# A change to a kernel

A Trainium2 kernel in raw Bass. Each change is traced through the code before it is run; then its result is given, and at the end why.

## The inputs

From the reference program:

~~~python
D_MODEL = 1024
BATCH = 1
SEQ = 256
DEPTH = 2
CHUNK = 64
EPS = 1e-6
CONV_CH = D_MODEL // 2
CONV_WIDTH = 31
GLA_HEADS = 4
GLA_DK = D_MODEL // 16
GLA_DV = D_MODEL // 8
GLA_GATE_RANK = 16
GLA_GATE_TAU = 16.0
FOX_HEADS = 16
FOX_HD = D_MODEL // FOX_HEADS
Q_BLOCK = 128
PEER_HEADS = 8
PEER_NKEYS = 128
PEER_N = PEER_NKEYS * PEER_NKEYS
PEER_QDIM = 256
PEER_TOPK = 16
PEER_TOKEN_BLOCK = 128
EVEN_IN = 2 * CONV_CH + 2 * GLA_HEADS * GLA_DK + 2 * GLA_HEADS * GLA_DV + GLA_GATE_RANK
ODD_IN = 3 * FOX_HEADS * FOX_HD + FOX_HEADS
DEPTH_2 = 1
N_Q_HEADS = 8
N_KV_HEADS = 2
HEAD_DIM = 64
Q_GROUP = N_Q_HEADS // N_KV_HEADS
ATT_WIDTH = N_Q_HEADS * HEAD_DIM
KV_WIDTH = N_KV_HEADS * HEAD_DIM
WINDOW = 128
ATT_BLOCK = 128
SGU_WIDTH = D_MODEL // 2
SGU_GROUPS = 8
SGU_GROUP_DIM = SGU_WIDTH // SGU_GROUPS
SGU_CHUNK = 128
N_BRANCHES = 2
IN_WIDTH = ATT_WIDTH + 2 * KV_WIDTH + 2 * SGU_WIDTH + N_BRANCHES * D_MODEL
D_FF = 256 * ((8 * D_MODEL // 3 + 255) // 256)
def setup_inputs(seed=0):
    out = dict(first_inputs(seed))
    for name, value in second_inputs(seed + 1).items():
        if name != "x":
            out[name + "_2"] = value
    return out
def setup_inputs(seed=0):
    import zlib
    import numpy as np
    out = dict(_drawn_inputs(seed))
    spreads = {}
    factors = {'ev_conv_ln_b': 4.533,
     'ev_gate_b': 2.918,
     'od_q_norm_g': 4.445,
     'od_k_norm_g': 4.658,
     'ffn_norm': 3.79,
     'q_norm_2': 8.0,
     'k_norm_2': 8.0,
     'sinks_2': 115.264,
     'sgu_norm_2': 5.371,
     'conv_b_2': 4.786,
     'b_s_2': 3.157,
     'ffn_norm_2': 2.836}
    for name, (base, spread) in spreads.items():
        noise = np.random.default_rng([zlib.crc32(name.encode()), seed]).standard_normal(out[name].shape)
        drawn = base * np.exp(spread * noise) if base else spread * noise
        out[name] = jnp.asarray(drawn.astype(out[name].dtype))
    for name, factor in factors.items():
        out[name] = (out[name] * factor).astype(out[name].dtype)
    return out
~~~

## The kernel

This version passes the check below. Parts that the changes do not touch are left out, as marked.

~~~python
from contextlib import ExitStack
import numpy as np
import concourse.bass as bass
from concourse import mybir
F32 = mybir.dt.float32
F32R = mybir.dt.float32r
BF16 = mybir.dt.bfloat16
F16 = mybir.dt.float16
I32 = mybir.dt.int32
U16 = mybir.dt.uint16
U32 = mybir.dt.uint32
ALU = mybir.AluOpType
ACT = mybir.ActivationFunctionType
AX = mybir.AxisListType
P = 128
T = 256
TB = T // P
D = 1024
KC = D // P
# ... lines 20 to 22 left out
RING = 3
BODY = 6
# ... lines 25 to 35 left out
FH, HD = 16, 64
PH, NK, TOPK = 8, 128, 16
NEG_BIG = -3.0e38
QH, KVH, GROUP = 8, 2, 4
SG, SGD = 8, 64
# ... lines 41 to 47 stand in the diff
    ctx = ExitStack()
    with ctx:
        def sb(name, shape, dt=F32):
# ... lines 51 to 53 left out
        bank = [ctx.enter_context(nc.psum_tensor(f"bank{i}", [P, 512], F32)) for i in range(8)]
# ... lines 55 to 61 left out
        one = sb("one", [P, 1])
# ... lines 63 to 67 left out
        qk_gain = sb("qk_gain", [P, 4])
# ... lines 69 to 102 left out
        def b3(ap, n):
            return ap.rearrange("p (a b) -> p a b", a=n)
        xv, sqv = b3(xT[:, :], KC), b3(sq, KC)
        x_both = b3(x_parts[:, :], KC)
        xh, xl = x_both[:, :, 0:T], x_both[:, :, T:2 * T]
# ... lines 108 to 138 left out
        o_qk, o_sq = carve(16 * T), carve(16 * T)
        o_n = o_sq
        o_v = carve(TB * D)
        o_z = [carve(T) for _ in range(6)]
        fx_tab = carve(FH * 3 * P)
# ... lines 144 to 146 left out
        fx_y = carve(TB * D)
# ... lines 148 to 153 left out
        s_qk, s_sq, s_n = carve(6 * T), carve(6 * T), carve(6 * T)
# ... lines 155 to 184 left out
        rows_dram = nc.dram_tensor("rows_dram", (FH, T), F32).ap()
        names = """gains_loaded ev_raw ev_squares ev_turned ev_tokens ev_blank ev_tables_loaded tables_loaded keys_loaded od_tables_loaded sb_tables_loaded stored
# ... lines 187 to 198 left out
            sb_sq sb_sum sb_log sb_root sb_qk_ready sgu_mean sgu_log gate_open sgu_root sgu_v_ready sgu_w_ready
# ... lines 200 to 202 left out
        x_quarter = [sem(f"x_quarter{i}") for i in range(4)]
        POOL, DVE, WHOLE = range(3)
        HALF = NK // 2
# ... lines 206 to 213 stand in the diff
                ("sb_in_c", "sb_in", 24, POOL), ("sb_ab", "sb_ab", 8, POOL), ("sb_out", "sb_out", 8, POOL),
                ("up", "up", 4, (POOL, DVE)), ("up_b", "up", 2 * FC - 4, DVE), ("down", "down", FC, DVE)]
        starts, maker = {}, []
        for name, _, count, who in RUNS:
            starts[name] = len(maker)
            maker += [who[j % 2] if isinstance(who, tuple) else who for j in range(count)]
# ... lines 220 to 228 left out
        def unit_bank(u):
            return bank[u % UNITS]
# ... lines 231 to 245 left out
        def _(sp):
            def load(src, k):
                dst = ring[:, k % RING, :]
                sp.dma_start(b3(dst, 2) if len(src.shape) == 3 else dst, src).then_inc(slot_loaded[k % RING], 16)
            def stream(name, array, count):
                k0, at = starts[name], 0
# ... lines 252 to 257 stand in the diff
                    return a[array][j]
                while (array, at) in loaded:
                    at += 1
                loaded.update((array, at + j) for j in range(count))
                done = 0
                while done < min(RING, count):
                    if k0 + done >= RING:
                        sp.wait_ge(*low_bits(k0 + done - RING))
                    load(piece(at + done), k0 + done)
                    if k0 + done == 0:
# ... lines 268 to 274 stand in the diff
                            sp.wait_ge(*low_bits(k0 + j, i))
                            load(a[array][bass.ds(i * BODY + (at + done + j), 1)].rearrange("o p n -> (o p) n"), k0 + done + j)
                    done += BODY * loops
                for j in range(done, count):
# ... lines 279 to 301 left out
        def _(pool):
# ... lines 303 to 324 left out
            def low(k, i=0, w=0):
                pool.wait_ge(g["w_hi_done"], i * BODY + highs_up_to(k))
                pool.tensor_tensor(w_lo[:, k % RING, :], ring[:, k % RING, :], w_hi[:, k % RING, :].bitcast(F32),
                                   ALU.subtract).then_inc(g["lo_pool"], 1)
# ... lines 329 to 338 left out
            def lows(name, first, end):
                k0 = starts[name] + first
                loops = (end - first) // BODY
                if loops > 1:
                    with pool.Fori(0, loops) as i:
                        for j in range(BODY):
                            if maker[k0 + j] == POOL:
                                low(k0 + j, i)
                else:
                    loops = 0
                for j in range(BODY * loops, end - first):
                    if maker[k0 + j] == POOL:
                        low(k0 + j)
            pool.memset(e_at, 0.0).then_inc(g["ev_blank"], 1)
            for layer in range(2):
                lows(f"wq{layer}", 0, 16)
                pool.wait_ge(g["x_lo_done"], (4, 16)[layer])
# ... lines 356 to 364 left out
                            quadruple(layer, groups * half + 3 + q, i)
                    for m in range(3 + 3 * loops, groups):
                        quadruple(layer, groups * half + m)
# ... lines 368 to 374 stand in the diff
                        step(pool.affine_select(out=tab[:, :, dst], in_=tab[:, :, src], compare_op=ALU.is_ge, fill=-1e30,
# ... lines 376 to 381 stand in the diff
                    lows("sb_in", 0, RING)
                    pool.wait_ge(g["x_ready"], 4 * 4)
# ... lines 384 to 406 left out
        def _(act):
# ... lines 408 to 410 left out
            def high(k, i=0):
# ... lines 412 to 415 left out
                if last >= 0:
                    act.wait_ge(g["pieces_used"], i * BODY + (last + 1))
                A(w_hi[:, k % RING, :], ring[:, k % RING, :], ACT.Copy).then_inc(g["w_hi_done"], 1)
            def highs(to):
                while nh[0] < min(to, total_pieces):
                    if maker[nh[0]] != WHOLE:
                        high(nh[0])
                    nh[0] += 1
            def split(src, ready):
                if n[0]:
                    act.wait_ge(g["pieces_used"], n[0])
                for j in range(4):
                    ready(j)
                    A(xh[:, 2 * j:2 * j + 2, :], b3(src[:, j * 512:(j + 1) * 512], 2), ACT.Copy).then_inc(g["x_hi_done"], 1)
            def raw_norm(k, each, units):
                def square(j):
                    act.wait_ge(g["x_ready"], 4 * (k - 1) + j + 1)
                    A(sq[:, j * 512:(j + 1) * 512], xT[:, j * 512:(j + 1) * 512], ACT.Square).then_inc(g["norm_squared"], 1)
                def raw(j):
# ... lines 435 to 441 left out
                act.wait_ge(g["pieces_used"], n[0])
# ... lines 443 to 454 left out
                A(bank[4][:, T:2 * T], rr, ACT.Copy).then_inc(g["root_spread"], 1)
# ... lines 456 to 458 left out
                for j in range(4):
# ... lines 460 to 462 left out
                    else:
                        act.wait_ge(g["pieces_used"], n[0])
                    A(xh[:, 2 * j:2 * j + 2, :], b3(h32[:, j * 512:(j + 1) * 512], 2), ACT.Copy).then_inc(g["x_hi_done"], 1)
                highs(n[0] + 2)
                if k != G_FFN2:
                    act.wait_ge(g["units_out"], u[0])
            def roots(pairs, count, log, done, value, sums_ready=None):
                for k, (dst, sums) in enumerate(pairs):
                    if sums_ready:
                        act.wait_ge(g[sums_ready], value + k + 1)
                    A(dst, sums, ACT.Ln, bias=eps[:, 0:1], scale=1.0 / count).then_inc(g[log], 1)
                if sums_ready:
                    highs(n[0] + 3)
                for k, (dst, _) in enumerate(pairs):
                    act.wait_ge(g[log], value + k + 1)
                    A(dst, dst, ACT.Exp, scale=-0.5).then_inc(g[done], 1)
            def unit(outs, func=ACT.Copy, pieces=2, scale=1.0, view=None):
                n[0] += pieces
                highs(n[0] + 2)
                act.wait_ge(g["pieces_used"], n[0])
                src = unit_bank(u[0])[:, 0:pieces * T]
                if view:
                    src = view(src)
                A(outs, src, func, scale=scale).then_inc(g["units_out"], 1)
                u[0] += 1
            def token_major(dst, width, j):
                return dst.rearrange("p (b n) -> p b n", b=TB)[:, :, j * T:(j + 1) * T]
            def unit_loop(units, dst_of, func=ACT.Copy):
                loops = units // UNITS
                highs(n[0] + 2)
                if func != ACT.Copy:
                    nc.scalar.preload_act_table(func)
                if loops:
                    with act.Fori(0, loops) as i:
                        for q in range(UNITS):
                            for j in range(2):
                                high(n[0] + 2 * q + 2 + j, i)
                            act.wait_ge(g["pieces_used"], i * BODY + (n[0] + 2 * q + 2))
                            A(dst_of(i, q), unit_bank(u[0] + q)[:, :], func).then_inc(g["units_out"], 1)
                n[0] += BODY * loops
                nh[0] += BODY * loops
                u[0] += UNITS * loops
                for q in range(units % UNITS):
                    unit(dst_of(loops, q), func)
# ... lines 507 to 596 left out
            def experts(layer):
                raw_norm(1 + 2 * layer, layer == 1, 8)
                for s in range(8):
                    act.wait_ge(g["key_scored"], 8 * layer + s + 1)
                    A(sco[:, s * 512:(s + 1) * 512], bank[4 + s % 4][:, :], ACT.Copy).then_inc(g["scores_out"], 1)
                def gelu(s, i=0):
                    act.wait_ge(g["summed"], i * BODY + (NK * layer + 2 * s + 2))
                    v = big[:, bass.ds(i * BODY * T + s * 512, 512)]
                    A(v, v, ACT.Gelu).then_inc(g["units_out"], 1)
                def second_half(p, i=0):
                    act.wait_ge(g["pieces_used"], i * BODY + (of_u[layer] + p + 1))
                    A(half_at(p), expert_bank(p)[:, T:2 * T],
                      ACT.Copy).then_inc(g["copied"], 1)
# ... lines 610 to 645 left out
                def v_chunk(k, i=0):
                    A(xh[:, (first_v + k) % RING, :], big[:, bass.ds(i * BODY * T + k * T, T)], ACT.Copy).then_inc(g["ax_hi"], 1)
# ... lines 648 to 671 left out
            def attention(p, filler):
                def exps(h):
                    S, PR, sm = p["s"][h % 2], p["p"][h % 2], p["small"][:, (h % 2) * 8:(h % 2) * 8 + 8]
                    act.wait_ge(g["at_masked"], p["base"] + h + 1)
                    A(PR[:, 0:P], S[:, 0:P], ACT.Exp, bias=sm[:, 0:1], accum_out=sm[:, 2:3])
                    A(PR[:, P:3 * P], S[:, P:3 * P], ACT.Exp, bias=sm[:, 1:2], accum_out=sm[:, 3:4])
                    last = A(sm[:, 4:6], sm[:, 0:2], ACT.Exp, bias=sinks[:, h:h + 1])
                    last.then_inc(g["at_exped"], 1)
                exps(0)
                for h in range(p["heads"]):
# ... lines 682 to 688 left out
                    A(p["pt"][h % 2], bank[6][:, 0:3 * P], ACT.Copy).then_inc(g["at_pt"], 1)
                    if h % 2:
                        act.wait_ge(g["at_mixed"], c + 1)
                        A(p["y"][:, h // 2, :], bank[7][:, 0:T], ACT.Copy).then_inc(g["at_y"], 1)
            def fox():
                def exps(h):
                    S, PR, top = fx_s[h % 4], fx_p[h % 4], fx_max[:, (h % 4) * 2:(h % 4) * 2 + 2]
                    act.wait_ge(g["fox_masked"], h + 1)
                    A(PR[:, 0:P], S[:, 0:P], ACT.Exp, bias=top[:, 0:1], scale=-1.0, accum_out=fox_sum(fx_sum, h, 0))
                    A(PR[:, P:3 * P], S[:, P:3 * P], ACT.Exp, bias=top[:, 1:2], scale=-1.0,
                      accum_out=fox_sum(fx_sum, h, 1)).then_inc(g["fox_exped"], 1)
                def turned_out(h):
                    act.wait_ge(g["fox_turned"], h + 1)
                    A(fx_pt[h % 4], bank[h % 4][:, 0:3 * P], ACT.Copy).then_inc(g["fox_pt_act"], 1)
                def high_half(half):
                    for j in range(2):
# ... lines 705 to 744 stand in the diff
            raw_norm(G_MIX2, False, 3)
            unit(s_v, pieces=1)
            act.wait_ge(g["units_out"], u[0])
            for s in range(3):
                A(s_sq[:, s * 512:(s + 1) * 512], s_qk[:, s * 512:(s + 1) * 512], ACT.Square).then_inc(g["sb_sq"], 1)
# ... lines 750 to 768 left out
            act.wait_ge(g["units_out"], u[0])
# ... lines 770 to 779 left out
            def half_out(m, j, i=0):
                act.wait_ge(g["pieces_used"], i * BODY + (n[0] + 2 * m + j + 1))
                if m >= 5:
                    act.wait_ge(g["ff_in"], i * BODY + (2 * (m - 5) + j + 1))
                A(f_half[(2 * m + j) % BODY], bank[f_bank[m % 3][j]][:, T:2 * T], ACT.Copy).then_inc(g["ff_half"], 1)
            def last_tap(m, i=0):
                if m < 2:
                    act.wait_ge(g["units_out"], u[0] + m + 1)
# ... lines 788 to 819 left out
            def down_chunk(k, i=0):
                A(xh[:, (first_down + k) % RING, :], f_act[:, bass.ds(i * BODY * T + k * T, T)], ACT.Copy).then_inc(g["ax_hi"], 1)
# ... lines 822 to 848 left out
        def _(dve):
# ... lines 850 to 857 left out
            xs, ax = [0], [0]
            def low_pair(src, j):
                dve.wait_ge(g["x_hi_done"], 4 * xs[0] + j + 1)
                c = slice(2 * j, 2 * j + 2)
                V.tensor_tensor(xl[:, c, :], b3(src, KC)[:, c, :], xh[:, c, :].bitcast(F32), ALU.subtract).then_inc(g["x_lo_done"], 1)
# ... lines 863 to 866 left out
            def low(k, i=0):
                dve.wait_ge(g["w_hi_done"], i * BODY + highs_up_to(k))
                V.tensor_tensor(w_lo[:, k % RING, :], ring[:, k % RING, :], w_hi[:, k % RING, :].bitcast(F32),
                                ALU.subtract).then_inc(g["lo_dve"], 1)
# ... lines 871 to 980 left out
            V.tensor_tensor(e_glr, unit_bank(0)[:, 0:T], rr, ALU.mult).then_inc(g["units_out"], 1)
# ... lines 982 to 1148 left out
            def top16(vals, idx, src, groups, width, every, keep_up):
                done = [0]
# ... lines 1151 to 1170 left out
            def experts(layer):
# ... lines 1172 to 1175 left out
                def keep_up(to=None):
                    to = added[0] + 1 if to is None else to
# ... lines 1178 to 1189 left out
                for tb in range(TB):
# ... lines 1191 to 1223 left out
                    V.tensor_tensor(slot3[:, (2 * TB + tb) * P:(2 * TB + tb + 1) * P].rearrange("p (h k) -> p h k", h=PH),
                                    cvv, cvv[:, :, 0:1].to_broadcast([P, PH, 16]), ALU.subtract).then_inc(g["gate_shifted"], 1)
# ... lines 1226 to 1282 left out
                with dve.Fori(0, groups // 3) as i:
                    for q in range(3):
# ... lines 1285 to 1287 left out
                        if q == 0:
                            dve.wait_ge(g["units_out"], u[0] - 32)
# ... lines 1290 to 1302 left out
                src = lambda k, i: big[:, bass.ds(i * BODY * T + k * T, T)]
# ... lines 1304 to 1311 left out
                dve.wait_ge(g["units_out"], u[0])
# ... lines 1313 to 1321 left out
                low(k0 + HALF - 1)
                chunk(k0, HALF - 1, src)
                ax[0] += HALF
                accumulated(f"v{layer}b", HALF, lambda k, i: src(HALF + k, i))
# ... lines 1326 to 1332 stand in the diff
                step(V.tensor_scalar(o_z[3], o_z[0], 0.0, None, ALU.min))
                settle()
                dve.wait_ge(g["od_z_log"], 1)
                step(V.tensor_tensor(o_z[4], o_z[2], o_z[3], ALU.subtract))
                settle()
                step(V.memset(o_z[0], 1.0))
                settle()
                V.tensor_tensor_scan(o_z[5], o_z[0], o_z[4], 0.0, ALU.mult, ALU.add).then_inc(g["od_bias_ready"], 1)
            def fox():
                def mask(h):
                    S, top = fx_s[h % 4], fx_max[:, (h % 4) * 2:(h % 4) * 2 + 2]
                    tab = fx_tab[:, h * 3 * P:(h + 1) * 3 * P]
                    dve.wait_ge(g["fox_score"], h + 1)
                    for b, cols in enumerate((slice(0, P), slice(P, 3 * P))):
                        last = V.tensor_tensor_reduce(S[:, cols], bank[h % 4][:, cols], tab[:, cols], -1.0, -NEG_BIG,
                                                      ALU.add, ALU.min, top[:, b:b + 1])
                    last.then_inc(g["fox_masked"], 1)
                def turned_out(h):
                    dve.wait_ge(g["fox_turned"], h + 1)
                    V.tensor_copy(fx_pt[h % 4], bank[h % 4][:, 0:3 * P]).then_inc(g["fox_pt_dve"], 1)
                def scale_half(half):
                    dve.wait_ge(g["fox_mixed"], 8 * half + 8)
# ... lines 1355 to 1364 stand in the diff
                        c = slice(2 * j, 2 * j + 2)
# ... lines 1366 to 1387 stand in the diff
                    if h < p["heads"]:
                        c = p["base"] + h
                        S, sm = p["s"][h % 2], p["small"][:, (h % 2) * 8:(h % 2) * 8 + 8]
# ... lines 1391 to 1396 left out
                        first = V.tensor_reduce(sm[:, 0:1], S[:, 0:P], AX.X, ALU.max, negate=True)
# ... lines 1398 to 1412 left out
            o_out = lambda s: b3(o_qk[:, s * 512:(s + 1) * 512], 2)
            raw_norm(G_OD, False, [("low", 2), ("low", 3), ("root", 0), ("h", 0), (o_out, 0), ("low", 4), ("low", 5), (o_out, 1), ("low", 6),
                                   ("split", 0), ("split", 1), ("split", 2), ("split", 3), (o_out, 2)])
# ... lines 1416 to 1426 stand in the diff
            n[0] += 25
            residual(8, True)
            experts(1)
            s_out = lambda s: b3(s_qk[:, s * 512:(s + 1) * 512], 2)
            raw_norm(G_MIX2, False, [("low", 3), ("root", 0), ("h", 0), (s_out, 0), ("low", 4), ("low", 5), (s_out, 1),
# ... lines 1432 to 1434 left out
            dve.wait_ge(g["units_out"], u[0] + 6)
            for tb in range(TB):
                v = s_gv[:, tb * 512:(tb + 1) * 512]
# ... lines 1438 to 1444 stand in the diff
                V.scalar_tensor_tensor(s_vn[:, tb * 512:(tb + 1) * 512], s_gv[:, tb * 512:(tb + 1) * 512],
                                       s_small[:, 6 + tb:7 + tb], s_norm, ALU.mult, ALU.mult).then_inc(g["sgu_v_ready"], 1)
# ... lines 1447 to 1453 left out
            dve.wait_ge(g["units_out"], u[0] + 8)
# ... lines 1455 to 1458 left out
            dve.wait_ge(g["units_out"], u[0])
            n[0] += 31
            gates = s_gate.rearrange("p (b c t) -> p b c t", b=2, c=KC)
            for c in range(KC):
                dve.wait_ge(g["pieces_used"], n[0] + c + 1)
# ... lines 1464 to 1545 left out
        def _(pe):
# ... lines 1547 to 1551 left out
            def raw_units(k, each, units):
# ... lines 1553 to 1559 left out
                def released(dst, w, ready):
                    hi, lo, low_ready = w
                    low_ready()
                    for c in range(KC):
                        rows = slice(c * P, (c + 1) * P)
# ... lines 1565 to 1572 left out
                for s in range(units):
# ... lines 1574 to 1577 left out
                    if u[0] >= UNITS:
                        pe.wait_ge(g["units_out"], u[0] - UNITS + 1)
                    for j in range(2):
# ... lines 1581 to 1583 left out
                        else:
                            last = features(dst, w, (wait("raw_hi"), wait("raw_lo")) if s == j == 0 else None)
                        last.then_inc(g["pieces_used"], 1)
# ... lines 1587 to 1590 left out
            xs, ax, sums = [0], [0], [0]
# ... lines 1592 to 1595 left out
            def weights_in_turn(at, i):
                k = n[0] + at
                pe.wait_ge(g["w_hi_done"], i * BODY + highs_up_to(k))
                return w_hi[:, k % RING, :], w_lo[:, k % RING, :], lambda: pe.wait_ge(*low_bits(k, i))
            def next_split():
                base = 4 * xs[0]
                xs[0] += 1
                def wait(half):
                    return lambda c: None if c % 2 else pe.wait_ge(g[half], base + c // 2 + 1)
                return wait("x_hi_done"), wait("x_lo_done")
            def features(dst, w, ready=None):
                hi, lo, low_ready = w
                rows = [slice(c * P, (c + 1) * P) for c in range(KC)]
                if ready:
                    low_ready()
                for c in range(KC):
                    if ready:
                        ready[0](c)
                    mm(dst, hi[:, rows[c]], xh[:, c, :], start=(c == 0), stop=False)
                    if ready:
                        mm(dst, lo[:, rows[c]], xh[:, c, :], start=False, stop=False)
                    else:
                        mm(dst, hi[:, rows[c]], xl[:, c, :], start=False, stop=False)
                if not ready:
                    low_ready()
                for c in range(KC):
                    if ready:
                        ready[1](c)
                        last = mm(dst, hi[:, rows[c]], xl[:, c, :], start=False, stop=(c == KC - 1))
                    else:
                        last = mm(dst, lo[:, rows[c]], xh[:, c, :], start=False, stop=(c == KC - 1))
                return last
            def tokens(dst, w, ready=None):
                hi, lo, low_ready = w
                low_ready()
                for b in range(TB):
                    for c in range(KC):
                        rows, t = slice(c * P, (c + 1) * P), slice(b * P, (b + 1) * P)
                        mm(dst[:, t], xh[:, c, t], hi[:, rows], start=(c == 0), stop=False)
# ... lines 1635 to 1647 stand in the diff
                            mm(dst, xh[:, 4 * j + c, t], hi[:, cols], start=first, stop=False, skip_group_check=True)
# ... lines 1649 to 1655 stand in the diff
                    last.then_inc(g["pieces_used"], 1)
                n[0] += 2
                u[0] += 1
            def unit(make, pieces=2, at=0, q=0, i=0, ready=None):
                if u[0] + q >= UNITS:
                    pe.wait_ge(g["units_out"], i * UNITS + (u[0] + q - UNITS + 1))
                for j in range(pieces):
                    w = weights_in_turn(at + j, i)
                    make(unit_bank(u[0] + q)[:, j * T:(j + 1) * T], w, ready if j == 0 else None).then_inc(g["pieces_used"], 1)
            def one_unit(make, pieces=2, ready=None):
                unit(make, pieces, ready=ready)
                n[0] += pieces
                u[0] += 1
            def unit_loop(units):
                loops = units // UNITS
                if loops:
                    with pe.Fori(0, loops) as i:
                        for q in range(UNITS):
                            unit(features, 2, 2 * q, q, i)
                n[0] += BODY * loops
                u[0] += UNITS * loops
                for q in range(units % UNITS):
                    one_unit(features)
            def wide(dst, k, i=0, ready=None, freeing=False):
                pe.wait_ge(g["w_hi_done"], i * BODY + highs_up_to(k))
                hi, lo = w_hi[:, k % RING, :], w_lo[:, k % RING, :]
                rows = [slice(c * P, (c + 1) * P) for c in range(KC)]
# ... lines 1683 to 1706 left out
                last.then_inc(g["pieces_used"], 1)
# ... lines 1708 to 1721 left out
            def add_to_stream():
                ready = next_split()
                for j in range(8):
                    w = weights_in_turn(0, 0)
                    features(bank[4 + j // 2][:, (j % 2) * T:(j % 2 + 1) * T], w, ready if j == 0 else None).then_inc(g["pieces_used"], 1)
                    n[0] += 1
            def clear_banks():
                any_finite = ident[:, :].bitcast(BF16)
                for j in range(4):
                    for half in range(2):
                        mm(bank[4 + j][:, half * T:(half + 1) * T], zeros[:, :], any_finite, start=(half == 0), stop=False,
                           skip_group_check=True)
            def accumulate(count, spread=None, final=True, peeled=0):
                def piece(at, i=0, final=False):
                    hi, lo = weights(at, i)
# ... lines 1737 to 1745 left out
                    last.then_inc(g["pieces_used"], 1)
# ... lines 1747 to 1813 left out
            def level(at, lv):
# ... lines 1815 to 1822 left out
                for f in range(2):
                    for b in range(TB):
                        for r in range(2):
                            rows = slice(64 * r, 64 * r + 64)
# ... lines 1827 to 1861 left out
            for c, dst in ((0, bank[7][:, 0:256]), (2, bank[7][:, 256:512]), (1, bank[6][:, 0:256])):
                for h in range(GH):
                    rows = slice(64 * (c % 2), 64 * (c % 2) + 64)
# ... lines 1865 to 1873 left out
            def outputs(r):
                rows = slice(64 * r, 64 * r + 64)
# ... lines 1876 to 1894 left out
            for j in range(8):
# ... lines 1896 to 1908 left out
                last.then_inc(g["pieces_used"], 1)
# ... lines 1910 to 1921 left out
            def experts(layer):
                raw_units(1 + 2 * layer, layer == 1, 8)
                pe.wait_ge(g["units_out"], u[0])
# ... lines 1925 to 1933 left out
                ready = next_split()
# ... lines 1935 to 1980 left out
            def attention(p, filler):
                def score(h):
                    c = p["base"] + h
                    rows = slice(64 * (h % 2), 64 * (h % 2) + 64)
# ... lines 1985 to 2011 left out
                    mm(dst, p["v"](0, h), PT[:, 0:T], start=True, stop=False)
                    mm(dst[:, P:T], p["v"](1, h), PT[:, T:3 * P], start=False, stop=True).then_inc(g["at_mixed"], 1)
# ... lines 2014 to 2020 stand in the diff
                    for lo, b, keys in ((0, 0, P), (P, 1, 2 * P)):
                        for h in (2 * j, 2 * j + 1):
                            at = 64 * (h % 2)
                            last = mm(bank[h % 4][:, lo:lo + keys], qk[at:at + 64, j, b * P:(b + 1) * P],
                                      qk[at:at + 64, 8 + j, 0:keys], start=True, stop=True)
                            if b:
                                last.then_inc(g["fox_score"], 1)
# ... lines 2028 to 2032 left out
                def mix(h):
                    pe.wait_ge(g["fox_pt_dve" if h % 2 else "fox_pt_act"], h // 2 + 1)
                    PT, cols = fx_pt[h % 4], slice((h % 8) * HD, (h % 8 + 1) * HD)
                    y = [bank[4 + 2 * (h // 8) + b][:, cols] for b in range(TB)]
                    v = [o_v[:, b * D + h * HD:b * D + h * HD + HD] for b in range(TB)]
                    mm(y[0], PT[:, 0:P], v[0], start=True, stop=True)
# ... lines 2039 to 2086 stand in the diff
            pe.wait_ge(g["units_out"], u[0] - UNITS + 1)
            pe.wait_ge(g["h_ready"], KC * G_MIX2)
            for b in range(TB):
                for c in range(KC):
                    last = mm(unit_bank(u[0])[:, b * P:(b + 1) * P], b3(h32, KC)[:, c, b * P:(b + 1) * P],
                              ring[:, n[0] % RING, c * P:(c + 1) * P], start=(c == 0), stop=(c == KC - 1))
            last.then_inc(g["pieces_used"], 1)
            n[0] += 1
            u[0] += 1
            ready = next_split()
            for c in range(KC):
                ready[0](c)
                ready[1](c)
            for s in range(2):
                token_unit()
            for s in range(2):
# ... lines 2103 to 2109 stand in the diff
            pe.wait_ge(g["sb_qk_ready"], 3)
            for gr in range(SG):
                for b in range(TB):
# ... lines 2113 to 2118 left out
            pe.wait_ge(g["units_out"], u[0])
            ready = next_split()
            for c in range(KC):
                if c >= 4:
                    pe.wait_ge(g["merged_out"], c - 3)
                hi, lo = weights(0, 0)
                for half in range(2):
                    for k in range(4 * half, 4 * half + 4):
# ... lines 2127 to 2129 left out
                        dst, rows = bank[c % 4][:, half * T:(half + 1) * T], slice(k * P, (k + 1) * P)
# ... lines 2131 to 2133 left out
                last.then_inc(g["pieces_used"], 1)
# ... lines 2135 to 2138 left out
            def up_unit(m, at, i=0, ready=None):
                for j in range(2):
                    if m >= 5:
                        pe.wait_ge(g["ff_in"], i * BODY + (2 * (m - 5) + j + 1))
                    elif m >= 3:
                        pe.wait_ge(g["units_out"], u[0])
                    wide(bank[f_bank[m % 3][j]], n[0] + at + j, i, None if j else ready, (m, j) == (FC - 1, 1))
            ready = next_split()
# ... lines 2147 to 2161 left out
def columns(w, order=None):
# ... lines 2163 to 2172 left out
def layout(i):
# ... lines 2174 to 2203 left out
    o["qk_gain"] = np.stack([np.tile(np.asarray(v)[0], 2) for v in
# ... lines 2205 to 2216 left out
    both = np.arange(2 * FC).reshape(2, FC).T.reshape(-1)
# ... lines 2218 to 2234 left out
~~~

## The check

Each version is built for the chip and then run in the instruction-level simulator with its race detector on. The run must end, and the outputs must be finite and agree with the reference within bounds. A version can fail by a data race, a semaphore race, a deadlock, NaN or inf, wrong values, a read of memory that it has not written, or a refusal by the build. The simulator fills memory that was never written with NaN and refuses most reads of bytes that still belong to an earlier tile.

## Change 1, to the kernel above

~~~diff
--- before.py
+++ after.py
@@ -41,7 +41,9 @@
 D_FF = 2816
 FC = D_FF // P
 FAR = 1e33
-SUM_GROUPS = [(0, 1, 2), (3, 4, 5), (6, 7), ()]
+SUM_ORDER = (0, 4, 1, 5, 2, 6, 3, 7)
+SUM_GROUPS = [(0, 1, 2), (3, 4, 5), (6, 7)]
+OD_ORDER = tuple(range(6)) + (16,) + tuple(range(6, 16)) + tuple(range(17, 25))
 G_EV, G_PEER0, G_OD, G_PEER1, G_MIX2, G_FFN2 = range(6)
 NORMS = 6
 def build(nc, a, out):
@@ -206,8 +208,8 @@
         RUNS = [("ev_in", "ev_in", 21, WHOLE), ("ev_out", "ev_out", 8, WHOLE),
                 ("wq0", "wq0", 16, POOL), ("u0", "u0", HALF, POOL), ("u0b", "u0", HALF, DVE),
                 ("v0", "v0", HALF, DVE), ("v0b", "v0", HALF, DVE),
-                ("od_in", "od_in", 2, POOL), ("od_in_b", "od_in", 12, DVE),
-                ("od_in_c", "od_in", 11, POOL), ("od_out", "od_out", 8, POOL),
+                ("od_in", "od_in", 2, POOL), ("od_in_b", "od_in", 15, DVE),
+                ("od_in_c", "od_in", 8, POOL), ("od_out", "od_out", 8, POOL),
                 ("wq1", "wq1", 16, POOL), ("u1", "u1", HALF, POOL), ("u1b", "u1", HALF, DVE),
                 ("v1", "v1", HALF, DVE), ("v1b", "v1", HALF, DVE),
                 ("sb_in", "sb_in", 3, POOL), ("sb_in_b", "sb_in", 3, DVE), ("sb_in_v", "sb_in", 1, WHOLE),
@@ -252,6 +254,8 @@
                 def piece(j):
                     if array == "ev_in":
                         return a[array][EV_ORDER[j]]
+                    if array == "od_in":
+                        return a[array][OD_ORDER[j]]
                     if array == "ev_out":
                         half, pair = 1 - j // 4, 2 * (j % 4)
                         return a[array][pair:pair + 2, :, half * 512:(half + 1) * 512].rearrange("o p n -> p o n")
@@ -268,7 +272,7 @@
                         for j in range(4):
                             sp.dma_start(xT[:, j * 512:(j + 1) * 512], a["x"][:, j * 512:(j + 1) * 512]).then_inc(x_quarter[j], 16)
                     done += 1
-                loops = (count - done) // BODY if not array.startswith("ev_") else 0
+                loops = (count - done) // BODY if not array.startswith("ev_") and array != "od_in" else 0
                 if loops:
                     with sp.Fori(0, loops) as i:
                         for j in range(BODY):
@@ -368,7 +372,6 @@
                 if layer == 0:
                     lows("od_in", 0, 2)
                     pool.wait_ge(g["x_ready"], 4 * 2)
-                    lows("od_in_c", 0, 11)
                     pool.wait_ge(g["fox_rows_spread"], 16)
                     tab = fx_tab.rearrange("p (h c t) -> p h c t", h=FH, c=3)
                     for dst, src in ((0, 1), (2, 2)):
@@ -376,6 +379,7 @@
                                                 base=0, pattern=[[0, FH], [-1, P]], channel_multiplier=1))
                     settle()
                     pool.memset(neg_row[:, 0:1], 0.0).then_inc(g["fox_table_ready"], 1)
+                    lows("od_in_c", 0, 8)
                     pool.wait_ge(g["od_qk_ready"], 8)
                     lows("od_out", 0, 8)
                 else:
@@ -705,40 +709,54 @@
                         act.wait_ge(g["fox_back"], 2 * half + j + 1)
                         c = slice(4 * half + 2 * j, 4 * half + 2 * j + 2)
                         A(xh[:, c, :], b3(bank[(4, 0)[half] + j][:, :], 2), ACT.Copy).then_inc(g["x_hi_done"], 1)
+                roots([(o_n[:, s * 512:(s + 1) * 512], bank[6 + k][:, :]) for k, s in enumerate(SUM_ORDER[6:])], HD,
+                      "od_log", "od_root", 6, "od_sum")
+                for h in range(4):
+                    exps(h)
+                n[0] += 2
                 act.wait_ge(g["pieces_used"], n[0])
+                A(token_major(o_v, D, 3), b3(bank[4][:, :], TB), ACT.Copy).then_inc(g["units_out"], 1)
+                u[0] += 1
                 for j in range(FH // 2):
-                    exps(2 * j)
-                    if j:
-                        turned_out(2 * j - 2)
-                    exps(2 * j + 1)
-                turned_out(FH - 2)
-                high_half(0)
+                    turned_out(2 * j)
+                    if j + 2 < FH // 2:
+                        exps(2 * j + 4)
+                        exps(2 * j + 5)
+                    if 1 <= j <= RING:
+                        highs(n[0] + j)
+                    if j == 6:
+                        high_half(0)
                 high_half(1)
             experts(0)
             raw_norm(G_OD, False, 3)
-            unit_loop(5, lambda i, q: o_qk[:, bass.ds(i * 1536 + (3 * 512 + q * 512), 512)])
             unit(o_z[0], pieces=1)
+            def o_unit(s):
+                unit(o_qk[:, s * 512:(s + 1) * 512])
+            o_unit(3)
             act.wait_ge(g["od_z_in"], 1)
             A(o_z[1], o_z[0], ACT.Abs).then_inc(g["act_step"], 1)
             act.wait_ge(g["act_step"], 3)
             A(o_z[1], o_z[1], ACT.Exp, scale=-1.0).then_inc(g["act_step"], 1)
             act.wait_ge(g["act_step"], 4)
             A(o_z[2], o_z[1], ACT.Ln, bias=1.0).then_inc(g["od_z_log"], 1)
+            o_unit(4)
+            act.wait_ge(g["od_bias_ready"], 1)
+            act.dma_start(rows_dram, o_z[5][0:FH, :]).then_inc(g["fox_rows_out"], 16)
+            o_unit(5)
+            act.wait_ge(g["fox_rows_out"], 16)
+            act.dma_start(fx_tab.rearrange("p (h t) -> p h t", h=FH)[:, :, P:3 * P],
+                          rows_dram.partition_broadcast(P)).then_inc(g["fox_rows_spread"], 16)
+            o_unit(6)
+            o_unit(7)
             act.wait_ge(g["units_out"], u[0])
-            for j in range(4):
-                for s in SUM_GROUPS[j]:
-                    A(o_sq[:, s * 512:(s + 1) * 512], o_qk[:, s * 512:(s + 1) * 512], ACT.Square).then_inc(g["od_sq"], 1)
+            for j in range(3):
+                for k in SUM_GROUPS[j]:
+                    v = slice(SUM_ORDER[k] * 512, (SUM_ORDER[k] + 1) * 512)
+                    A(o_sq[:, v], o_qk[:, v], ACT.Square).then_inc(g["od_sq"], 1)
                 unit(token_major(o_v, D, j), view=lambda s: b3(s, TB))
-                if j == 0:
-                    act.wait_ge(g["od_bias_ready"], 1)
-                    act.dma_start(rows_dram, o_z[5][0:FH, :]).then_inc(g["fox_rows_out"], 16)
-                if j == 1:
-                    act.wait_ge(g["fox_rows_out"], 16)
-                    act.dma_start(fx_tab.rearrange("p (h t) -> p h t", h=FH)[:, :, P:3 * P],
-                                  rows_dram.partition_broadcast(P)).then_inc(g["fox_rows_spread"], 16)
-                roots([(o_n[:, s * 512:(s + 1) * 512], bank[4 + s % 4][:, :]) for s in SUM_GROUPS[j]], HD,
-                      "od_log", "od_root", 3 * j, "od_sum")
-            highs(n[0] + 3)
+                if j < 2:
+                    roots([(o_n[:, SUM_ORDER[k] * 512:(SUM_ORDER[k] + 1) * 512], bank[4 + k % 4][:, :]) for k in SUM_GROUPS[j]], HD,
+                          "od_log", "od_root", 3 * j, "od_sum")
             fox()
             others(8)
             experts(1)
@@ -1326,7 +1344,7 @@
                 residual(NK, False)
             experts(0)
             def log_sigmoid_rows():
-                dve.wait_ge(g["units_out"], u[0] + 9)
+                dve.wait_ge(g["units_out"], u[0] + 4)
                 dve.wait_ge(g["od_tables_loaded"], 16)
                 V.tensor_scalar(o_z[0], o_z[0], o_fb[:, 0:1], None, ALU.add).then_inc(g["od_z_in"], 1)
                 dve.wait_ge(g["od_z_in"], 1)
@@ -1355,10 +1373,11 @@
                     inv = fx_inv[:, 16 * half:16 * half + 16]
                     step(V.reciprocal(inv, fx_sum[:, 16 * half:16 * half + 16]))
                     settle()
-                    for b in range(TB):
-                        of_head = inv[:, 8 * b:8 * b + 8].rearrange("p (h o) -> p h o", o=1).to_broadcast([P, 8, HD])
-                        V.tensor_tensor(b3(fx_y[:, b * D + half * 512:b * D + half * 512 + 512], 8),
-                                        b3(bank[4 + 2 * half + b][:, :], 8), of_head, ALU.mult).then_inc(g["fox_scaled"], 1)
+                    for q in range(2):
+                        for b in range(TB):
+                            of_head = inv[:, 8 * b + 4 * q:8 * b + 4 * q + 4].rearrange("p (h o) -> p h o", o=1).to_broadcast([P, 4, HD])
+                            V.tensor_tensor(b3(fx_y[:, b * D + half * 512 + q * T:b * D + half * 512 + (q + 1) * T], 4),
+                                            b3(bank[4 + 2 * half + b][:, q * T:(q + 1) * T], 4), of_head, ALU.mult).then_inc(g["fox_scaled"], 1)
                 def low_half(half):
                     for j in (2 * half, 2 * half + 1):
                         dve.wait_ge(g["x_hi_done"], 4 * xs[0] + j + 1)
@@ -1366,22 +1385,24 @@
                         V.tensor_tensor(xl[:, c, :], b3(bank[(4, 0)[half] + j % 2][:, :], 2), xh[:, c, :].bitcast(F32),
                                         ALU.subtract).then_inc(g["x_lo_done"], 1)
                 settle()
+                for h in range(4):
+                    mask(h)
                 for j in range(FH // 2):
-                    mask(2 * j)
-                    if j:
-                        turned_out(2 * j - 1)
-                    mask(2 * j + 1)
+                    turned_out(2 * j + 1)
+                    if j + 2 < FH // 2:
+                        mask(2 * j + 4)
+                        mask(2 * j + 5)
                     if j == 5:
                         scale_half(0)
-                turned_out(FH - 1)
+                    if j == 6:
+                        low_half(0)
                 scale_half(1)
-                low_half(0)
                 low_half(1)
                 xs[0] += 1
-            def head_norm(first, count, raw, dst, gain, root, ready):
-                for s in range(first, count):
+            def head_norm(order, raw, dst, gain, root, ready):
+                for k, s in enumerate(order):
                     v = dst[:, s * 512:(s + 1) * 512]
-                    dve.wait_ge(g[root], s + 1)
+                    dve.wait_ge(g[root], k + 1)
                     V.scalar_tensor_tensor(v, raw[:, s * 512:(s + 1) * 512], gain(s), v, ALU.mult, ALU.mult).then_inc(g[ready], 1)
             def attention(p):
                 for h in range(p["heads"] + 1):
@@ -1416,11 +1437,13 @@
             dve.wait_ge(g["tables_loaded"], 32)
             step(V.tensor_scalar(qk_gain[:, 0:1], qk_gain[:, 0:1], HD ** -0.5, None, ALU.mult))
             step(V.tensor_scalar(qk_gain[:, 2:3], qk_gain[:, 2:3], HD ** -0.5, None, ALU.mult))
-            for k in range(5, 12):
+            for k in range(5, 8):
                 low(starts["od_in_b"] + k)
             log_sigmoid_rows()
+            for k in range(8, 15):
+                low(starts["od_in_b"] + k)
             of_qk = lambda s: qk_gain[:, 0:1] if s < 4 else qk_gain[:, 1:2]
-            head_norm(0, 8, o_qk, o_n, of_qk, "od_root", "od_qk_ready")
+            head_norm(SUM_ORDER, o_qk, o_n, of_qk, "od_root", "od_qk_ready")
             dve.wait_ge(g["fox_table_ready"], 1)
             fox()
             u[0] += 13
@@ -1438,7 +1461,7 @@
                 step(V.tensor_tensor(s_gv2[:, tb * 512:(tb + 1) * 512], v, v, ALU.mult))
             settle()
             V.tensor_reduce(s_small[:, 0:2], b3(s_gv2, TB), AX.X, ALU.add).then_inc(g["sgu_mean"], 1)
-            head_norm(0, 3, s_qk, s_n, lambda s: qk_gain[:, 2:3] if s < 2 else qk_gain[:, 3:4],
+            head_norm(range(3), s_qk, s_n, lambda s: qk_gain[:, 2:3] if s < 2 else qk_gain[:, 3:4],
                       "sb_root", "sb_qk_ready")
             dve.wait_ge(g["sgu_root"], 1)
             for tb in range(TB):
@@ -1635,13 +1658,15 @@
                         mm(dst[:, t], xl[:, c, t], hi[:, rows], start=False, stop=False)
                         last = mm(dst[:, t], xh[:, c, t], lo[:, rows], start=False, stop=(c == KC - 1))
                 return last
-            def token_unit():
+            def token_unit(to=None):
                 if u[0] >= UNITS:
                     pe.wait_ge(g["units_out"], u[0] - UNITS + 1)
+                if to is None:
+                    to = unit_bank(u[0])
                 for j in range(2):
                     hi, lo, low_ready = weights_in_turn(j, 0)
                     for b in range(TB):
-                        dst, t = unit_bank(u[0])[:, b * T:(b + 1) * T], slice(b * P, (b + 1) * P)
+                        dst, t = to[:, b * T:(b + 1) * T], slice(b * P, (b + 1) * P)
                         for c in range(4):
                             cols = slice(c * T, (c + 1) * T)
                             first = j == 0 and b == 0 and c == 0
@@ -1649,7 +1674,7 @@
                             mm(dst, xl[:, 4 * j + c, t], hi[:, cols], start=False, stop=False, skip_group_check=True)
                     low_ready()
                     for b in range(TB):
-                        dst, t = unit_bank(u[0])[:, b * T:(b + 1) * T], slice(b * P, (b + 1) * P)
+                        dst, t = to[:, b * T:(b + 1) * T], slice(b * P, (b + 1) * P)
                         for c in range(4):
                             cols = slice(c * T, (c + 1) * T)
                             last = mm(dst, xh[:, 4 * j + c, t], lo[:, cols], start=False, stop=False, skip_group_check=True)
@@ -2014,7 +2039,7 @@
             def fox():
                 qk = b3(o_n, 16)
                 def scores(j):
-                    pe.wait_ge(g["od_qk_ready"], 4 + j // 2 + 1)
+                    pe.wait_ge(g["od_qk_ready"], 2 * (j // 2) + 2)
                     if j >= 2:
                         pe.wait_ge(g["fox_pt_act"], j - 1)
                         pe.wait_ge(g["fox_pt_dve"], j - 1)
@@ -2039,48 +2064,77 @@
                     mm(y[1], PT[:, P:2 * P], v[0], start=True, stop=False)
                     mm(y[1], PT[:, 2 * P:3 * P], v[1], start=False, stop=True).then_inc(g["fox_mixed"], 1)
                 def back(half):
-                    pe.wait_ge(g["fox_scaled"], 2 * half + 2)
                     for j in range(2):
+                        pe.wait_ge(g["fox_scaled"], 4 * half + 2 * j + 2)
                         for c in (4 * half + 2 * j, 4 * half + 2 * j + 1):
                             for b in range(TB):
                                 at = (c % 2) * T + b * P
                                 last = nc.tensor.transpose(bank[(4, 0)[half] + j][:, at:at + P],
                                                            fx_y[:, b * D + c * P:b * D + (c + 1) * P], ident[:, :])
                         last.then_inc(g["fox_back"], 1)
+                ready = next_split()
+                def projected(j, half, w, ready=None):
+                    hi, lo, low_ready = w
+                    low_ready()
+                    dst = bank[4 + j // 2][:, (j % 2) * T:(j % 2 + 1) * T]
+                    for c in range(4 * half, 4 * half + 4):
+                        if ready:
+                            ready[0](c)
+                        rows = slice(c * P, (c + 1) * P)
+                        mm(dst, hi[:, rows], xh[:, c, :], start=(c == 0 and j % 2 == 0), stop=False, skip_group_check=True)
+                        mm(dst, lo[:, rows], xh[:, c, :], start=False, stop=False, skip_group_check=True)
+                    for c in range(4 * half, 4 * half + 4):
+                        if ready:
+                            ready[1](c)
+                        last = mm(dst, hi[:, c * P:(c + 1) * P], xl[:, c, :], start=False, stop=False, skip_group_check=True)
+                    return last
+                pe.wait_ge(g["units_out"], u[0])
                 scores(0)
+                scores(1)
+                pe.wait_ge(g["od_log"], 5)
+                token_unit(bank[4])
                 for j in range(FH // 2):
-                    if j + 1 < FH // 2:
-                        scores(j + 1)
                     turn(2 * j)
                     turn(2 * j + 1)
+                    if j == 1:
+                        pe.wait_ge(g["units_out"], u[0])
                     if j:
                         mix(2 * j - 2)
                         mix(2 * j - 1)
-                back(0)
+                    if j + 2 < FH // 2:
+                        scores(j + 2)
+                    if j == 6:
+                        back(0)
+                w = [weights_in_turn(j, 0) for j in range(RING)]
+                projected(0, 0, w[0], ready)
                 mix(FH - 2)
                 mix(FH - 1)
+                projected(1, 0, w[1])
+                projected(2, 0, w[2])
                 back(1)
-                pe.wait_ge(g["x_lo_done"], 4 * xs[0] + 2)
-            def head_sums(s, src, done, mean):
-                if s >= 4:
-                    pe.wait_ge(g[mean], s - 3)
+                for j in range(RING):
+                    projected(j, 1, w[j], None if j else ready).then_inc(g["pieces_used"], 1)
+                n[0] += RING
+                for j in range(RING, 8):
+                    features(bank[4 + j // 2][:, (j % 2) * T:(j % 2 + 1) * T], weights_in_turn(0, 0)).then_inc(g["pieces_used"], 1)
+                    n[0] += 1
+            def head_sums(k, s, src, done, mean):
+                if k >= 4:
+                    pe.wait_ge(g[mean], k - 3)
                 for rows in (slice(0, 64), slice(64, 128)):
-                    last = mm(bank[4 + s % 4][rows, :], one[rows, :].to_broadcast([64, 64]), src[rows, s * 512:(s + 1) * 512],
+                    last = mm(bank[4 + k % 4][rows, :], one[rows, :].to_broadcast([64, 64]), src[rows, s * 512:(s + 1) * 512],
                               start=True, stop=True)
                 last.then_inc(g[done], 1)
             experts(0)
             raw_units(G_OD, False, 3)
-            one_unit(features, ready=next_split())
-            unit_loop(4)
-            one_unit(features, 1)
-            for j in range(4):
+            one_unit(features, 1, ready=next_split())
+            unit_loop(5)
+            for j in range(3):
                 token_unit()
-                for s in SUM_GROUPS[j]:
-                    pe.wait_ge(g["od_sq"], s + 1)
-                    head_sums(s, o_sq, "od_sum", "od_log")
-            pe.wait_ge(g["units_out"], u[0])
+                for k in SUM_GROUPS[j]:
+                    pe.wait_ge(g["od_sq"], k + 1)
+                    head_sums(k, SUM_ORDER[k], o_sq, "od_sum", "od_log")
             fox()
-            add_to_stream()
             experts(1)
             raw_units(G_MIX2, False, 3)
             pe.wait_ge(slot_loaded[n[0] % RING], 16 * (n[0] // RING + 1))
@@ -2103,7 +2157,7 @@
                 one_unit(features)
             for s in range(3):
                 pe.wait_ge(g["sb_sq"], s + 1)
-                head_sums(s, s_sq, "sb_sum", "sb_log")
+                head_sums(s, s, s_sq, "sb_sum", "sb_log")
             one_unit(features)
             pe.wait_ge(g["sgu_v_ready"], 2)
             pe.wait_ge(g["sgu_w_ready"], 1)
~~~

### Trace

1. Hunks in order.
- Constants: `SUM_ORDER`, a shorter `SUM_GROUPS`, and `OD_ORDER`, which puts piece 16 seventh.
- RUNS: `od_in_b` 12 to 15 (DVE), `od_in_c` 11 to 8 (POOL).
- SP: `od_in` pieces are permuted and the loop is off.
- Pool: `lows("od_in_c")` moves behind `fox_table_ready`.
- ACT: fox is pipelined two pairs deep. The last token unit is read from `bank[4]`, the z unit comes first, both row DMAs come earlier, and squares and roots follow `SUM_ORDER`.
- DVE: `log_sigmoid_rows` waits for +4 and the lows are split around it. `scale_half` makes four quarter writes, `low_half(0)` moves to j==6, and `head_norm` takes an order.
- PE: `token_unit(to)`, a new `scores` wait, and `back` waits per j. `projected` replaces part of `add_to_stream`, and the `x_lo_done` wait is removed. `head_sums(k, s)`.

2. Piece counts. 2+15+8 = 25, and `OD_ORDER` has 6+1+10+8 = 25. PE takes raw 0..5, z at 6, five units 7..16, and tokens 17..24, so the POOL run starts exactly at the first token piece. DVE's raw list ends at low 6; `range(5, 8)` gives pieces 7..9 and `range(8, 15)` gives 10..16. No piece is skipped.

3. Can the z round trip lock? Pieces are counted from the start of `od_in`. ACT's z unit has n=7 and highs up to piece 8. `o_unit(3)` has n=9 and makes highs 9 and 10; high 10 needs `pieces_used` 8, which rests on low 7. Then ACT waits for `od_z_in`. DVE's low 9 has its high, and its wait for three raw units plus z (+4) is met. The bias follows, and low 10 is made after it. No cycle. The spread DMA follows `fox_rows_out` 16, and Pool waits for 16 on `fox_rows_spread` before its selects. Pool's token lows come later, but ACT issues the spread before the token units, so Pool reaches them.

4. Sums and roots. Group k uses bank 4+k%4. k=4 waits for `od_log` 1, and k=7 waits for 4, which frees bank 7 from k=3. The last two roots read `bank[6+k]`, banks 6 and 7, with value 6, so `od_sum` 7 and 8: correct. With n=23, their `highs(n[0] + 3)` reaches piece 25, which needs `pieces_used` 23, already met. `head_norm` finishes s=0, 4, 1, 5, ...; `scores(0)` and `scores(1)` need s=0 and 4 and wait for 2, while `scores(2)` needs s=1 and 5 and waits for 4. That agrees.

5. The token unit in bank 4. PE waits for `od_log` 5, so the Ln of k=4 has read bank 4. ACT copies it after `pieces_used` 25. PE at j==1 waits for `units_out` before the first mix writes bank 4 or reads `o_v`. ACT's exps 0..3 need only scores 0 and 1, both ahead of the token unit. No lock and no overlap here.

6. The four-slot rotation. First trip: turn 0 and 1, then `scores(2)` waits for `fox_pt_act` 1 and `fox_pt_dve` 1 before rewriting banks 0 and 1. Middle, j=3: `exps(10)` overwrites `fx_p[2]` after `turned_out(6)` saw turn 6; `exps(11)` needs mask 11, which follows DVE's `turned_out(7)`. `fx_pt[h % 4]` is rewritten only after turn(h), which PE issues behind mix(h-4), and matmuls complete in program order. The last trip, j=7, has no new scores. The rotation holds.

7. Quarter scaling against `back(0)`. For half 0 the DVE operations are, in order:
- q=0 b=0 reads `bank[4]` columns 0:256.
- q=0 b=1 reads `bank[5]` columns 0:256.
- q=1 b=0 reads `bank[4]` columns 256:512.
- q=1 b=1 reads `bank[5]` columns 256:512.

Each increments `fox_scaled`. `pe.wait_ge(g["fox_scaled"], 4 * half + 2 * j + 2)` with half=0, j=0 asks for 2. The source is complete at that count: chunks 0 and 1 are the first 256 columns of `fx_y` for each b. Is the destination free? `bank[(4, 0)[half] + j]` is bank 4, and `at = (c % 2) * T + b * P` gives 0, 128, 256, 384. So the c=1 transposes write bank 4 columns 256:512, which the third DVE operation may still be reading.

8. Does another semaphore order them? Before `back(0)`, PE at j==6 waits for exped heads 12 and 13 and for the fx_pt copies of heads 10 and 11. DVE issues `turned_out(11)`, `mask(14)` and `mask(15)` at j==5 before `scale_half(0)`, and `turned_out(13)` only after it. None of PE's waits implies the third scale operation, and `fox_scaled` 2 does not either. This is a write-after-read race on identical bytes. It is also same-bank access by TensorE and VectorE, which the Trainium skill's PSUM page says the hardware neither arbitrates nor stalls. For half 1 the destinations are banks 0 and 1 while scaling reads 6 and 7, so that half is clear.

9. The removed `x_lo_done` wait. ACT's `high_half(0)` reads bank 4 and raises `x_hi_done`; DVE's `low_half(0)` then reads the same bank 4 to form `xl`. PE's `projected(0, 0, w[0], ready)` targets `bank[4][:, 0:T]`. Its first loop calls only `ready[0](c)`, the x_hi wait, before `mm(dst, hi[:, rows], ...)`. `low_ready()` concerns the weight low alone. `ready[1]` comes in the second loop, after bank 4 has been overwritten. DVE's subtraction of the first pair is therefore unordered with PE's write: a second race, which could also spoil `xl`.

10. Remaining places. `back(1)` into banks 0 and 1 follows the final turned copies through mix 14 and 15. `projected(1)` and `projected(2)` run after `ready[1]` has covered both x_lo pairs. Bank 4's second half starts without `first_mm`, and its bits were cleared by j=0, so it overwrites. The `features` calls into banks 6 and 7 follow `fox_scaled` 8, awaited by `back(1)`. The three held weights occupy three different slots, and their highs need at most `pieces_used` 25. No deadlock appears.

11. Weighing: two unordered PSUM overlaps on bank 4 stand on printed lines, met in the order `back(0)` against the third scale operation, then `projected(0)` against `low_half(0)`. Both lack ordering on every schedule, and nothing earlier blocks the run. Wrong values could follow but would come later. The forecast is a data race, first in `back(0)`.

Verdict before the run: it fails with a data race (chance of passing: 3 in 100).

### Result

The version failed with a data race.

~~~text
PsumBankConflict: PSUM bank conflict (core 0): PE WRITE(bank4) and the earlier DVE READ(bank4) both use PSUM bank 4, partitions 0-31, and nothing orders them: the earlier instruction is DVE instruction #1409 and engine PE is only synchronized with DVE instructions through #1408.
Prior Instruction I-5961 : DVE TensorTensor out=[dt.float32@big_set+22860:[[32768, 128], [1, 256]]] in=[dt.float32@bank4_set+256:[[512, 128], [1, 256]], dt.float32@big_set+22576:[[32768, 128], [1, 4], [0, 64]]] op=AluOpType.mult  update:S[fox_scaled]++1
Current Instruction I-10594 :  PE Matmult wait:S[fox_scaled]>=2 out=[dt.float32@bank4_set:[[512, 128], [1, 128]]] in=[dt.float32@ident_set:[[128, 128], [1, 128]], dt.float32@big_set+22604:[[32768, 128], [1, 128]]] start_tensor_calc=True stop_tensor_calc=True is_transpose=True tile_size=(128, 128) tile_position=(0, 0) 
~~~

## Trying a fix

Steps 7 and 8 found this fault: the reader at `bank4_set+256` is the third quarter operation, while PE waits only for `fox_scaled` 2. Bank 4 is free at 3, bank 5 at 4. Step 9's unordered `projected(0)` write against `low_half(0)` is mended too.

~~~diff
--- before.py
+++ after.py
@@ -2066,5 +2066,5 @@
                 def back(half):
                     for j in range(2):
-                        pe.wait_ge(g["fox_scaled"], 4 * half + 2 * j + 2)
+                        pe.wait_ge(g["fox_scaled"], 4 * half + j + 3)
                         for c in (4 * half + 2 * j, 4 * half + 2 * j + 1):
                             for b in range(TB):
@@ -2107,4 +2107,5 @@
                         back(0)
                 w = [weights_in_turn(j, 0) for j in range(RING)]
+                ready[1](0)
                 projected(0, 0, w[0], ready)
                 mix(FH - 2)
~~~

Counts 3 and 4 cover the last DVE reads of banks 4 and 5; 7 and 8 cover the sources of half 1. `ready[1](0)` orders `projected(0)` after the subtraction from bank 4. DVE reaches `low_half(0)` from `back(0)` and ACT's `high_half(0)` alone, neither of which needs `projected`, so no cycle arises. A fault in lines left out, such as the operand layout or buffer reuse, could still show, but a pass is likely. Chance of passing: 83 in 100.

The patched version passed the check.

The run confirms that the two patched waits clear the race detector; it was not on a chip, and neither hunk was run alone. The patch cures the fault. Half 1 waits for 7 at j=0 where 6 suffices. The forecast's "`back(0)` and ACT's `high_half(0)` alone" is false: `low_half(0)` also follows `turned_out(13)`, which waits for `fox_turned` 14, still ahead of `projected`.

## Why change 1 failed

The deciding rule, in the message and on the Trainium skill's PSUM page, is that accesses by two engines to one bank and quadrant need ordering even at disjoint columns. Before the change, the wait for 2 covered both of the half's multiplies, so every read was finished. On a chip, by the same page, overlapping accesses raise `PSUM_COLLISION` and mostly give the reader wrong data; the c=1 transposes can also overwrite unread values.

The trace in hindsight. The forecast was right, and steps 7 and 8 decided it. The first conflicting write is the c=0 transpose, at columns disjoint from the third multiply's; the same-bytes case that step 8 names belongs to c=1 and follows it.

The second race of step 9 was not shown by a run, since the message stops at the first. The code supports it: the first loop of `projected(0, 0, w[0], ready)` writes bank 4 after weight waits and x_hi waits, while `low_half(0)` may still read it. In the patched version `ready[1](0)` waits for the first pair's x_lo before that write. The removed wait for `4 * xs[0] + 2` had done the same for both pairs; the second pair, in bank 5, is covered by `ready[1]` in the second loop, ahead of `projected(2, 0, w[2])`.

To carry over. When a PSUM read is split into smaller pieces and the consumer's wait covers only the pieces that make its source, check separately that this count or another wait also covers every earlier read by another engine of the bank and quadrant the consumer writes, whatever the columns. Where a wait is removed, check each bank it had kept from being overwritten.
